# A change to a kernel

A Trainium2 kernel in Tile for eight cores. Each change is traced through the code before it is run; then its result is given, and at the end why.

## The reference

~~~python
import math
import jax, jax.numpy as jnp
from jax import lax
import numpy as np
D_MODEL = 2048
BATCH = 1
SEQ = 256
DEPTH = 1
CHUNK = 64
D_MIX = D_MODEL
D_LRU = D_MIX // 2
N_LRU_HEADS = 8
LRU_HEAD_DIM = D_LRU // N_LRU_HEADS
D_SC = D_MIX - D_LRU
N_SC_GROUPS = 16
SC_GROUP_DIM = D_SC // N_SC_GROUPS
LRU_CONV_W = 4
SC_CONV_W = 3
RG_C = 8.0
D_FF = 5632
EPS = 1e-6
D_IN = 2 * D_LRU + 3 * D_SC
kernel_name = "hybrid_rglru_shortconv_macaron_block"
def rmsnorm(x, g):
    xf = x.astype(jnp.float32)
    y = xf * lax.rsqrt(jnp.mean(xf * xf, axis=-1, keepdims=True) + EPS)
    return (y * g.astype(jnp.float32)).astype(x.dtype)
def swiglu(x, w_gate, w_up, w_down):
    return (jax.nn.silu(x @ w_gate) * (x @ w_up)) @ w_down
def causal_dwconv(x, w, b=None):
    k_w = w.shape[0]
    s = x.shape[1]
    xp = jnp.pad(x, ((0, 0), (k_w - 1, 0), (0, 0)))
    y = xp[:, 0:s] * w[0]
    for k in range(1, k_w):
        y = y + xp[:, k:k + s] * w[k]
    if b is not None:
        y = y + b
    return y
def rg_lru(x, w_r, b_r, w_i, b_i, lam):
    bsz, s, _ = x.shape
    xh = x.reshape(bsz, s, N_LRU_HEADS, LRU_HEAD_DIM)
    r = jax.nn.sigmoid(jnp.einsum('bshd,hde->bshe', xh, w_r) + b_r).reshape(bsz, s, D_LRU)
    i = jax.nn.sigmoid(jnp.einsum('bshd,hde->bshe', xh, w_i) + b_i).reshape(bsz, s, D_LRU)
    log_a = -RG_C * r.astype(jnp.float32) * jax.nn.softplus(-lam.astype(jnp.float32))
    a = jnp.exp(log_a)
    mult = jnp.sqrt(-jnp.expm1(2.0 * log_a))
    b = mult * (i.astype(jnp.float32) * x.astype(jnp.float32))
    def combine(left, right):
        a_l, b_l = left
        a_r, b_r_ = right
        return a_l * a_r, a_r * b_l + b_r_
    _, h = lax.associative_scan(combine, (a, b), axis=1)
    return h.astype(x.dtype)
def setup_float32(seed: int = 0) -> dict:
    key = jax.random.key(0)
    ks = jax.random.split(key, 32)
    f32 = jnp.float32
    def nrm(k, shape, fan_in):
        return jax.random.normal(k, shape, f32) * (fan_in ** -0.5)
    def gain(k, shape):
        return 1.0 + 0.05 * jax.random.normal(k, shape, f32)
    L = DEPTH
    u = jax.random.uniform(ks[20], (L, D_LRU), f32, 0.9, 0.999)
    a0 = u ** (1.0 / RG_C)
    lam = jnp.log(a0) - jnp.log1p(-a0)
    return {
        "x": jax.random.normal(ks[0], (BATCH, SEQ, D_MODEL), f32),
        "ffn1_pre_g": gain(ks[1], (L, D_MODEL)),
        "ffn1_w_gate": nrm(ks[2], (L, D_MODEL, D_FF), D_MODEL),
        "ffn1_w_up": nrm(ks[3], (L, D_MODEL, D_FF), D_MODEL),
        "ffn1_w_down": nrm(ks[4], (L, D_FF, D_MODEL), D_FF),
        "ffn1_post_g": gain(ks[5], (L, D_MODEL)),
        "mix_pre_g": gain(ks[6], (L, D_MODEL)),
        "w_in": nrm(ks[7], (L, D_MODEL, D_IN), D_MODEL),
        "lru_conv_w": nrm(ks[8], (L, LRU_CONV_W, D_LRU), LRU_CONV_W),
        "lru_conv_b": 0.01 * jax.random.normal(ks[9], (L, D_LRU), f32),
        "lru_w_r": nrm(ks[10], (L, N_LRU_HEADS, LRU_HEAD_DIM, LRU_HEAD_DIM), LRU_HEAD_DIM),
        "lru_b_r": 0.01 * jax.random.normal(ks[11], (L, N_LRU_HEADS, LRU_HEAD_DIM), f32),
        "lru_w_i": nrm(ks[12], (L, N_LRU_HEADS, LRU_HEAD_DIM, LRU_HEAD_DIM), LRU_HEAD_DIM),
        "lru_b_i": 0.01 * jax.random.normal(ks[13], (L, N_LRU_HEADS, LRU_HEAD_DIM), f32),
        "lru_lambda": lam,
        "sc_conv_w": nrm(ks[14], (L, SC_CONV_W, D_SC), SC_CONV_W),
        "w_out": nrm(ks[15], (L, D_MIX, D_MODEL), D_MIX),
        "mix_post_g": gain(ks[16], (L, D_MODEL)),
        "ffn2_pre_g": gain(ks[17], (L, D_MODEL)),
        "ffn2_w_gate": nrm(ks[18], (L, D_MODEL, D_FF), D_MODEL),
        "ffn2_w_up": nrm(ks[19], (L, D_MODEL, D_FF), D_MODEL),
        "ffn2_w_down": nrm(ks[21], (L, D_FF, D_MODEL), D_FF),
        "ffn2_post_g": gain(ks[22], (L, D_MODEL)),
    }
def reference_float32(x, ffn1_pre_g, ffn1_w_gate, ffn1_w_up, ffn1_w_down, ffn1_post_g,
              mix_pre_g, w_in, lru_conv_w, lru_conv_b, lru_w_r, lru_b_r, lru_w_i, lru_b_i,
              lru_lambda, sc_conv_w, w_out, mix_post_g,
              ffn2_pre_g, ffn2_w_gate, ffn2_w_up, ffn2_w_down, ffn2_post_g):
    h = x
    for l in range(DEPTH):
        f = swiglu(rmsnorm(h, ffn1_pre_g[l]), ffn1_w_gate[l], ffn1_w_up[l], ffn1_w_down[l])
        h = h + 0.5 * rmsnorm(f, ffn1_post_g[l])
        u = rmsnorm(h, mix_pre_g[l])
        z = u @ w_in[l]
        o = np.cumsum([0, D_LRU, D_LRU, D_SC, D_SC, D_SC]).tolist()
        lru_x = z[..., o[0]:o[1]]
        lru_gate = z[..., o[1]:o[2]]
        sc_b = z[..., o[2]:o[3]]
        sc_c = z[..., o[3]:o[4]]
        sc_x = z[..., o[4]:o[5]]
        xc = causal_dwconv(lru_x, lru_conv_w[l], lru_conv_b[l])
        y_lru = rg_lru(xc, lru_w_r[l], lru_b_r[l], lru_w_i[l], lru_b_i[l], lru_lambda[l])
        y_lru = y_lru * jax.nn.gelu(lru_gate)
        y_sc = sc_b * causal_dwconv(sc_c * sc_x, sc_conv_w[l])
        y = jnp.concatenate([y_lru, y_sc], axis=-1) @ w_out[l]
        h = h + rmsnorm(y, mix_post_g[l])
        f = swiglu(rmsnorm(h, ffn2_pre_g[l]), ffn2_w_gate[l], ffn2_w_up[l], ffn2_w_down[l])
        h = h + 0.5 * rmsnorm(f, ffn2_post_g[l])
    return h
_drawn_inputs = setup_float32
def setup_float32(seed=0):
    import zlib
    import numpy as np
    out = dict(_drawn_inputs(seed))
    spreads = {}
    factors = {'lru_conv_b': 3.309, 'lru_b_r': 64.0, 'lru_b_i': 52.549, 'ffn2_post_g': 3.577}
    for name, (base, spread) in spreads.items():
        noise = np.random.default_rng([zlib.crc32(name.encode()), seed]).standard_normal(out[name].shape)
        drawn = base * np.exp(spread * noise) if base else spread * noise
        out[name] = __import__('jax').numpy.asarray(drawn.astype(out[name].dtype))
    for name, factor in factors.items():
        out[name] = (out[name] * factor).astype(out[name].dtype)
    return out
def setup_inputs():
    return {k: jnp.asarray(v).astype(jnp.bfloat16) for k, v in setup_float32(0).items()}
def reference(**inputs):
    out = reference_float32(**{k: v.astype(jnp.float32) for k, v in inputs.items()})
    return jax.tree.map(lambda v: v.astype(jnp.bfloat16), out)
~~~

## The kernel

This version passes the check below. Parts that the changes do not touch are left out, as marked.

~~~python
import concourse.tile as tile
import concourse.bass as bass
from concourse import mybir
from concourse.masks import make_identity
BF = mybir.dt.bfloat16
F32 = mybir.dt.float32
I32 = mybir.dt.int32
AX = ("core_a", "core_b", "hbm")
A = mybir.ActivationFunctionType
ALU = mybir.AluOpType
EPS = 1e-6
D = 2048
# ... lines 13 to 27 left out
S = 0.41275518 ** 0.5
# ... lines 29 to 31 left out
def kernel(tc, ins, outs):
    nc = tc.nc
    pid = nc.partition_id()
# ... lines 35 to 42 left out
    ):
        def bank(dtype=F32, n=512):
            return pp.tile([128, n], dtype, name="bank", tag="bank")
        def T(name, shape, dtype=F32):
            return tp.tile(shape, dtype, name=name)
        def rsqrt(x, out, name, n):
            y = T("rq_y" + name, [128, n])
            t = T("rq_t" + name, [128, n])
            nc.vector.tensor_scalar(y[:].bitcast(I32), x.bitcast(I32), -0.5, MAGIC, ALU.mult, ALU.add)
            nc.vector.scalar_tensor_tensor(t[:], y[:], S, y[:], ALU.mult, ALU.mult)
            nc.vector.tensor_tensor(t[:], t[:], x, ALU.mult)
            nc.vector.scalar_tensor_tensor(t[:], t[:], C1, t[:], ALU.add, ALU.mult)
            nc.vector.scalar_tensor_tensor(out, t[:], C0, y[:], ALU.add, ALU.mult)
        onesb = cp.tile([128, 128], BF, name="onesb")
        nc.vector.memset(onesb[:], 1.0)
        pre = cp.tile([128, 2], F32, name="pre")
        nc.scalar.activation(pre[:, 0:1], onesb[:, 0:1], A.Silu)
        warm = bank()
        for _ in range(20):
            nc.tensor.matmul(warm[:, 0:128], onesb[:], onesb[:], start=True, stop=True)
        xh = [sp4.tile([128, D], BF, name=f"xh{h}", tag="s4") for h in range(2)]
        xsrc = ins["x"][0]
# ... lines 65 to 67 left out
        grow = cp.tile([16, 128], BF, name="grow")
        nc.scalar.dma_start(out=grow[:], in_=ins["ffn1_pre_g"][0].rearrange("(a b) -> a b", b=128))
        idf = cp.tile([128, 128], F32, name="idf")
        make_identity(nc, idf[:])
        idb = cp.tile([128, 128], BF, name="idb")
        nc.vector.tensor_copy(idb[:], idf[:])
        prow_b = cp.tile([80, 128], BF, name="prow_b")
        nc.gpsimd.memset(prow_b[:], 0.0)
        q = nc.gpsimd
        for i, n in enumerate(("ffn1_post_g", "mix_pre_g", "mix_post_g", "ffn2_pre_g")):
            q.dma_start(out=prow_b[16 * i:16 * i + 16, :], in_=ins[n][0].rearrange("(a b) -> a b", b=128))
        q.dma_start(out=prow_b[64:68, :], in_=ins["lru_conv_w"][0])
        q.dma_start(out=prow_b[68:69, :], in_=ins["lru_conv_b"][:, :])
        q.dma_start(out=prow_b[69:70, :], in_=ins["lru_b_r"][0])
        q.dma_start(out=prow_b[70:71, :], in_=ins["lru_b_i"][0])
        q.dma_start(out=prow_b[71:72, :], in_=ins["lru_lambda"][:, :])
        q.dma_start(out=prow_b[72:75, :], in_=ins["sc_conv_w"][0])
        gprow = cp.tile([8, 256], BF, name="gprow")
        q.dma_start(out=gprow[:], in_=ins["ffn2_post_g"][0].rearrange("(c n) -> c n", n=256))
        flow = []
        def wdma(out, in_, depth):
            i = nc.sync.dma_start(out=out, in_=in_)
            if depth and len(flow) >= depth:
                tc.add_manual_dep(i.ins, flow[-depth].ins.name, mybir.DependencyInfo(mybir.DependencyClass.Sync, mybir.DependencyReason.DATA), reason="short DMA queue")
            flow.append(i)
        wgu = wp.tile([128, 16, 1408], BF, name="wgu")
        wdn = wp.tile([128, 6, D], BF, name="wdn")
        nc.gpsimd.memset(wdn[0:64, 0, :], 0.0)
        def load_gu(f, lo, hi, step, depth=None):
            g = ins[f + "_w_gate"][0].rearrange("(k p) n -> p k n", p=128)
            u = ins[f + "_w_up"][0].rearrange("(k p) n -> p k n", p=128)
            for k in range(lo, hi, step):
                wdma(wgu[:, k:k + step, 0:704], g[:, k:k + step, :], depth)
                wdma(wgu[:, k:k + step, 704:1408], u[:, k:k + step, :], depth)
        def load_dn(f, depth=None):
            s = ins[f + "_w_down"][0]
            wdma(wdn[64:128, 0, :], s[0:64, :], depth)
            m = s[64:704, :].rearrange("(k p) n -> p k n", p=128)
            for c in range(4):
                for a, b in ((0, 3), (3, 5)):
                    wdma(wdn[:, 1 + a:1 + b, 512 * c:512 * c + 512], m[:, a:b, 512 * c:512 * c + 512], depth)
        load_gu("ffn1", 0, 4, 1)
        xo = [sp4.tile([16, D], BF, name=f"xo{h}", tag="s4") for h in range(2)]
        for h in range(2):
            nc.sync.dma_start(out=xo[h][:], in_=xsrc[bass.ds(pid * 16 + 128 * h, 16), :])
        load_gu("ffn1", 4, 16, 1)
        load_dn("ffn1")
        win = cp.tile([128, 16, 5, 128], BF, name="win")
        wi = ins["w_in"][0].rearrange("(k p) (s n) -> p k s n", p=128, s=5)
        wri = cp.tile([128, 2, 128], BF, name="wri")
# ... lines 118 to 129 stand in the diff
        onesd = cp.tile([128, 128], BF, name="onesd")
        nc.gpsimd.memset(onesd[:], 1.0 / D)
        onesf = cp.tile([128, 128], F32, name="onesf")
        nc.gpsimd.memset(onesf[:], 1.0)
        epsm = cp.tile([128, 128], F32, name="epsm")
        nc.gpsimd.memset(epsm[:], EPS / 128)
        hids = [cp.tile([128, 6, 128], BF, name=f"hid{h}") for h in range(2)]
# ... lines 137 to 147 stand in the diff
                s = sems.pop(0)
                n = cc.remote_dma_broadcast_einops(dst, src, remote_sem=s, **kw)
                cc.wait_inc(s, n, acquire=[dst])
            def mm(out, l, r, st, sp_):
                nc.tensor.matmul(out, l, r, start=st, stop=sp_)
            g1pre = cp.tile([128, 16], F32, name="g1pre")
            uT0 = [cp.tile([128, 16, 128], BF, name=f"uT0{h}") for h in range(2)]
            hT = [cp.tile([128, 16, 16], F32, name=f"hT{h}") for h in range(2)]
            pg_ = bank(BF, 1024)
            nc.tensor.transpose(pg_[:, 0:16], grow[:], idb[0:16, 0:16])
            nc.vector.tensor_copy(g1pre[:], pg_[:, 0:16])
            for h in range(2):
                db0 = 0
                for gi, n in enumerate((4, 3, 4, 2, 3)):
                    pt = bank(BF, 1024)
                    for i in range(n):
                        nc.tensor.transpose(pt[:, 128 * i:128 * i + 128], xh[h][:, 128 * (db0 + i):128 * (db0 + i) + 128], idb[:])
                    if gi % 2 == 0:
                        nc.vector.tensor_tensor(uT0[h][:, db0:db0 + n, :], pt[:, 0:128 * n].rearrange("p (a b) -> p a b", a=n), g1pre[:, db0:db0 + n].unsqueeze(2).to_broadcast([128, n, 128]), ALU.mult)
                    else:
                        for i in range(n):
                            nc.scalar.activation(uT0[h][:, db0 + i, :], pt[:, 128 * i:128 * i + 128], A.Copy, scale=g1pre[:, db0 + i:db0 + i + 1])
                    db0 += n
            rb0 = [cp.tile([128, 128], F32, name=f"rb0{h}") for h in range(2)]
            def x_rstd(h):
                junk = sp4.tile([128, D], BF, name="junk", tag="s4")
                ss = T("ss", [128, 2])
                rs = T("rs0", [128, 1])
                nc.scalar.activation(junk[:], xh[h][:], A.Square, accum_out=ss[:, 0:1])
                nc.vector.tensor_scalar(ss[:, 1:2], ss[:, 0:1], 1.0 / D, EPS, ALU.mult, ALU.add)
                rsqrt(ss[:, 1:2], rs[:], "1", 1)
                dg = T("dg", [128, 128])
                nc.vector.tensor_scalar(dg[:], idf[:], rs[:], None, ALU.mult)
                def f():
                    b = bank()
                    mm(b[:, 0:128], onesf[:], dg[:], True, True)
                    nc.vector.tensor_copy(rb0[h][:], b[:, 0:128])
                return f
            pT = cp.tile([128, 80], F32, name="pT")
            g1post, gmpre, gmpost, g2pre = [pT[:, 16 * i:16 * i + 16] for i in range(4)]
            sp = cp.tile([128, 8], F32, name="sp")
            c4, n4 = sp[:, 1:2], sp[:, 2:3]
            dcw = cp.tile([128, 10, 128], BF, name="dcw")
            e16 = cp.tile([128, 16], F32, name="e16")
            bd = cp.tile([128, 128], F32, name="bd")
            rep = cp.tile([8, 16, 8], BF, name="rep")
            gpf = cp.tile([128, 256], F32, name="gpf")
            def params():
                pb = bank(BF, 1024)
                nc.tensor.transpose(pb[:, 0:80], prow_b[:], idb[0:80, 0:80])
                nc.vector.tensor_copy(pT[:], pb[:, 0:80])
                nc.vector.tensor_scalar(g1post, g1post, 0.5, None, ALU.mult)
                nc.scalar.activation(sp[:, 0:1], pT[:, 71:72], A.Softplus, scale=-1.0)
                nc.scalar.activation(sp[:, 3:4], sp[:, 0:1], A.Silu)
                for j, col in enumerate((64, 65, 66, 67, 68, 69, 70, 72, 73, 74)):
                    nc.vector.tensor_scalar(dcw[:, j, :], idf[:], pT[:, col:col + 1], None, ALU.mult)
                nc.vector.tensor_reduce(out=e16[:], in_=idf[:].rearrange("p (t c) -> p t c", c=8), axis=mybir.AxisListType.X, op=ALU.add)
                nc.vector.tensor_scalar(bd[:].rearrange("p (t c) -> p t c", c=8), e16[:].unsqueeze(2).to_broadcast([128, 16, 8]), 1.0 / D, None, ALU.mult)
                nc.vector.tensor_copy(rep[:], idf[0:8, 0:8].unsqueeze(1).to_broadcast([8, 16, 8]))
            def params2():
                nc.vector.tensor_scalar(sp[:, 1:2], sp[:, 0:1], -4.0, None, ALU.mult)
                nc.vector.tensor_scalar(sp[:, 2:3], sp[:, 0:1], 4.0, None, ALU.mult)
                b = bank()
                mm(b[:, 0:256], rep[:].rearrange("k t c -> k (t c)"), gprow[:], True, True)
                nc.vector.tensor_scalar(gpf[:], b[:, 0:256], 0.5, None, ALU.mult)
            def res_x(h):
                px = bank()
                for db in range(16):
                    mm(px[:, 16 * db:16 * db + 16], xo[h][:, 128 * db:128 * db + 128], idb[0:16, 0:16], True, True)
                nc.vector.tensor_copy(hT[h][:], px[:, 0:256].rearrange("p (a b) -> p a b", a=16))
            class Mix:
                def __init__(self):
                    self.ev = []
                def add(self, t, fn):
                    self.ev.append((t, fn))
                    self.ev.sort(key=lambda e: e[0])
# ... lines 224 to 226 left out
                def run(self, fill):
                    for cost, fn in fill:
                        self.due()
                        fn()
                        self.ev = [(t - cost, f) for t, f in self.ev]
                def need(self, e, attr):
                    while not getattr(e, attr):
                        self.wait(max(0.0, self.ev[0][0]))
# ... lines 235 to 237 left out
                def flush(self):
                    while self.ev:
                        self.wait(self.ev[0][0])
            mix = Mix()
            def spin(n):
                b = bank()
                for _ in range(n):
                    mm(b[:, 0:128], onesb[:], onesb[:], True, True)
            class GU:
                def __init__(self, mov, rb, hid):
                    self.mov, self.rb, self.hid, self.b, self.k = mov, rb, hid, None, 0
                def one(self, i, k, first, last):
                    if self.b is None:
                        self.b = [bank() for _ in range(3)]
                    mm(self.b[i // 4][:, 128 * (i % 4):128 * (i % 4) + 128], wgu[:, k, 128 * i:128 * i + 128], self.mov(k), first, last)
                TAIL = 4
                def step(self):
                    k = self.k
                    if k < 16 - self.TAIL:
                        self.k += 1
                        mix.run([(0.066, lambda i=i: self.one(i, k, k == 0 and i % 4 == 0, False)) for i in range(11)])
                        return
                    self.k = 16
                    self.begin()
                    for i in range(11):
                        mix.run([(0.066, lambda k=k: self.one(i, k, False, k == 15 and i in (3, 7, 10))) for k in range(16 - self.TAIL, 16)])
                        if i in (3, 7, 10):
                            self.finish(i)
                def begin(self):
                    self.gm = big.tile([128, 6, 128], F32, name="gm")
                    self.sil = big.tile([128, 6, 128], F32, name="sil")
                def finish(self, i):
                    b = [x[:].rearrange("p (a n) -> p a n", a=4) for x in self.b]
                    gm, sil, hid = self.gm, self.sil, self.hid
                    rb = lambda n, lo=0: self.rb[lo:128].unsqueeze(1).to_broadcast([128 - lo, n, 128])
                    if i == 3:
                        nc.vector.tensor_tensor(gm[:, 0:4, :], b[0], rb(4), ALU.mult)
                        nc.scalar.activation(sil[64:128, 0:4, :], gm[0:64, 0:4, :], A.Silu)
                        nc.scalar.activation(sil[0:64, 1:5, :], gm[64:128, 0:4, :], A.Silu)
                    elif i == 7:
                        nc.vector.tensor_tensor(gm[:, 4:6, :], b[1][:, 0:2, :], rb(2), ALU.mult)
                        nc.vector.tensor_tensor(sil[:, 1:3, :], sil[:, 1:3, :], rb(2), ALU.mult)
                        nc.vector.tensor_tensor(hid[64:128, 0, :], sil[64:128, 0, :], gm[64:128, 5, :], ALU.mult)
                        nc.scalar.activation(sil[64:128, 4:6, :], gm[0:64, 4:6, :], A.Silu)
                        nc.scalar.activation(sil[0:64, 5, :], gm[64:128, 4, :], A.Silu)
                        nc.vector.tensor_tensor(hid[:, 1:3, :], sil[:, 1:3, :], b[1][:, 2:4, :], ALU.mult)
                        nc.vector.tensor_tensor(sil[:, 3:6, :], sil[:, 3:6, :], rb(3), ALU.mult)
                    else:
                        nc.vector.tensor_tensor(hid[:, 3:6, :], sil[:, 3:6, :], b[2][:, 0:3, :], ALU.mult)
            def down_block(c, lhs, w, part, after, split=False, act=(0, 1, 2, 3)):
# ... lines 288 to 295 left out
                def f(i):
                    if i == 0:
                        b[0] = bank()
                    mm(ps(b[0][:]), lhs[i][0](), cols(w[:, lhs[i][1], :]), i == 0, i == n - 1)
                    if i == n - 1:
                        if c not in act:
                            nc.vector.tensor_copy(cols(part[:]), ps(b[0][:]))
                        else:
                            nc.scalar.copy(cols(part[:]), ps(b[0][:]))
                        after(c)
                mix.run([(0.263, lambda i=i: f(i)) for i in range(n)])
            def ffn_lhs(gu):
                return [((lambda k=k: gu.hid[:, k, :]), k) for k in range(6)]
            class Exchange:
                def __init__(self, s, gpost, gpre, offs=None):
# ... lines 311 to 317 stand in the diff
                def piece(self, c):
                    h = self.h
                    bcast(rec[h][:, 512 * c:512 * c + 512], self.part[:, 512 * c:512 * c + 512], rearrange="R (S t) c -> S (R t) c")
                    self.later(c // 3, lambda: self.red(c))
                def red(self, c):
                    h = self.h
                    if c < self.nred:
                        return
                    while self.nred < c:
                        self.red(self.nred)
                    self.nred = c + 1
                    if c == 0:
                        self.red_b = bank()
                    for i in range(4):
                        db = 4 * c + i
# ... lines 333 to 374 stand in the diff
                for i in range(2):
                    nc.gpsimd.tensor_copy(h2c[:, i, :, :], hT[h][:].rearrange("p (c i) t -> p i t c", i=2)[:, i, :, :])
                def tr():
                    b = bank()
                    for i in range(2):
                        nc.tensor.transpose(b[:, 128 * i:128 * i + 128], h2c[:, i].rearrange("p t c -> p (t c)"), idf[:])
                    nc.vector.tensor_copy(hrow[h][:], b[:, 0:256].rearrange("p (j n) -> p j n", j=2))
# ... lines 382 to 388 stand in the diff
                gu[0].step()
                if 2 <= k < 12:
                    gu[1].step()
                if k in side:
                    side[k]()
            gu[1].step()
            gu[1].step()
            for c in range(4):
                down_block(c, ffn_lhs(gu[0]), wdn, ex[0].part, ex[0].piece)
            gu[1].step()
# ... lines 399 to 404 stand in the diff
            load_gu("ffn2", 0, 16, 2, 2)
            xbuf = cp.tile([128, 4 + 256], BF, name="xbuf")
            vbuf = cp.tile([128, 2 + 256], BF, name="vbuf")
# ... lines 408 to 433 stand in the diff
                    q, gz = self.gelu, self.gz
                    nc.vector.scalar_tensor_tensor(q[:], q[:], 1.0 / 0.044715, gz[:], ALU.add, ALU.mult)
                    nc.scalar.activation(q[:], q[:], A.Tanh, scale=0.7978845608028654 * 0.044715)
                def gelu2(self):
                    q, gz = self.gelu, self.gz
                    nc.vector.scalar_tensor_tensor(q[:], q[:], 1.0, gz[:], ALU.add, ALU.mult)
                def conv(self):
                    o = self.o
                    pc = self.zx[:, 128:256]
                    mm(pc, dcw[:, 4, :], onesb[:], True, False)
                    for k in range(4):
                        mm(pc, dcw[:, k, :], xbuf[:, o + k:o + k + 128], False, k == 3)
                    self.xc = T("xc", [128, 128], BF)
                    nc.vector.tensor_copy(self.xc[:], pc)
                def gates(self):
                    h, o = self.h, self.o
                    pg = bank()
                    for j in range(2):
                        mm(pg[:, 128 * j:128 * j + 128], dcw[:, 5 + j, :], onesb[:], j == 0, False)
                    for j in range(2):
                        mm(pg[:, 128 * j:128 * j + 128], wri[:, j, :], self.xc[:], False, j == 1)
                    tri = T("tri", [128, 2, 128])
                    nc.scalar.activation(tri[:].rearrange("p a b -> p (a b)"), pg[:, 0:256], A.Tanh, scale=0.5)
                    a = T("a", [128, 128])
                    a2 = T("a2", [128, 128])
                    th = T("th", [128, 128])
                    nc.scalar.activation(a[:], tri[:, 0, :], A.Exp, scale=c4, bias=c4)
                    nc.scalar.activation(th[:], tri[:, 0, :], A.Tanh, scale=n4, bias=n4)
                    nc.scalar.activation(a2[:], a[:], A.Square)
                    self.tri, self.a, self.a2, self.th = tri, a, a2, th
                def lru1(self):
                    self.bx, self.m2 = T("bx", [128, 128]), T("m2", [128, 128])
                    bx, m2 = self.bx, self.m2
                    nc.vector.scalar_tensor_tensor(bx[:], self.tri[:, 1, :], 1.0, self.xc[:], ALU.add, ALU.mult)
                    nc.vector.scalar_tensor_tensor(m2[:], self.a2[:], 1.0, self.th[:], ALU.add, ALU.mult)
                    nc.vector.tensor_tensor(bx[:], bx[:], m2[:], ALU.mult)
                def lru2(self):
                    h, o = self.h, self.o
                    bx, a = self.bx, self.a
                    rm = T("rm", [128, 128])
                    rsqrt(self.m2[:], rm[:], "128", 128)
                    nc.vector.tensor_tensor(bx[:], bx[:], rm[:], ALU.mult)
                    init = 0.0 if h == 0 else hs[:, 127:128]
                    nc.vector.tensor_tensor_scan(hs[:, o:o + 128], a[:], bx[:], init, ALU.mult, ALU.add)
                    nc.vector.scalar_tensor_tensor(self.y[:, 0, :], self.gelu[:], 0.25, hs[:, o:o + 128], ALU.mult, ALU.mult)
                def c(self):
# ... lines 480 to 486 stand in the diff
                    o = self.o
                    self.zin(4, self.zg[:, 128:256])
                    nc.vector.tensor_tensor(vbuf[:, 2 + o:2 + o + 128], self.zg[:, 128:256], self.cs[:], ALU.mult)
# ... lines 490 to 496 stand in the diff
                    for k in range(3):
                        mm(pv, dcw[:, 7 + k, :], vbuf[:, o + k:o + k + 128], k == 0, k == 2)
                    nc.vector.tensor_tensor(self.y[:, 1, :], pv, self.bs[:], ALU.mult)
                def out(self, e):
                    lhs = [((lambda: self.y[:, 1, :]), 1), ((lambda: self.y[:, 0, :]), 0)]
# ... lines 502 to 508 stand in the diff
            m[0].gate()
            m[0].conv()
            m[0].gelu1()
            ex[1].red(2)
            m[0].c()
            m[0].gates()
            m[0].gelu2()
            m[0].lru1()
            ex[1].red(3)
# ... lines 518 to 528 stand in the diff
            m[1].gate()
            m[1].conv()
            m[1].gelu1()
            m[1].c()
            m[1].gates()
            m[1].gelu2()
            m[1].lru1()
            ex[2].red(0)
            ex[2].red(1)
            m[1].xx()
            ex[2].red(2)
            ex[2].red(3)
            m[1].b()
# ... lines 542 to 566 stand in the diff
                def red(j):
                    if j == 0:
                        st["b"] = bank()
                    b = st["b"]
                    for r in range(8):
                        mm(b[:, 128 * j:128 * j + 128], idb[:], recf[h][:, r, 128 * j:128 * j + 128], r == 0, r == 7)
                    if j == 1:
                        junk = T("junkf", [128, 256], BF)
                        ss = T("ssf", [128, 1])
                        nc.scalar.activation(junk[:], b[:, 0:256], A.Square, accum_out=ss[:])
                        fg = T("fg", [128, 256])
                        nc.vector.tensor_tensor(fg[:], b[:, 0:256], gpf[:], ALU.mult)
                        st["ss"], st["fg"] = ss, fg
                        mix.add(0.4, stat)
                def stat():
                    b = bank()
                    mm(b[:, 0:1], epsm[:], onesf[:, 0:1], True, False)
                    mm(b[:, 0:1], bd[:], st["ss"][:], False, True)
                    ms = T("msf", [128, 2])
                    rsqrt(b[:, 0:1], ms[:, 1:2], "f", 1)
                    ob = T("ob", [128, 256], BF)
                    nc.vector.scalar_tensor_tensor(ob[:], st["fg"][:], ms[:, 1:2], hrow[h][:].rearrange("p j n -> p (j n)"), ALU.mult, ALU.add)
                    bcast(evf[h], ob[:], repeat="R p f -> S p R f")
                    dst = outs[0][0][128 * h:128 * h + 128, :].rearrange("(r t) (c n) -> (t c) r n", r=8, n=256)
                    nc.sync.dma_start(out=dst, in_=evf[h])
                def send(c):
                    if c % 2 == 1:
                        j = c // 2
                        bcast(recf[h][:, :, 128 * j:128 * j + 128], part_[:].rearrange("p (c n) -> p c n", n=256)[:, :, 128 * j:128 * j + 128], rearrange="R (S t) c n -> S (t c) R n")
                        mix.add(4.0 if j == 0 else 3.0, lambda: red(j))
                return send
            for h in range(2):
                part_ = sp4.tile([128, D], BF, name="part", tag="s4")
                snd = final(h, part_)
                for c in range(4):
                    down_block(c, ffn_lhs(gu2[h]), wdn, part_, snd, True, act=(1, 3))
            mix.flush()
~~~

## The check

Each version is built for the chip and then run in the instruction-level simulator with its race detector on. The run must end, and the outputs must be finite and agree with the reference within bounds. A version can fail by a data race, a semaphore race, a deadlock, NaN or inf, wrong values, a read of memory that it has not written, or a refusal by the build. The simulator fills memory that was never written with NaN and refuses most reads of bytes that still belong to an earlier tile. Tile gives a tile its slot at its first write; tiles of one tag take their slots in the order in which the code first writes them, while other ready work may be reordered; a deadlock over slots is found when the kernel is built. The race detector takes semaphore waits and drains, with what follows from them, as order. Queue order serves between TensorE's matmuls and transposes, except in the row-tile case below; on another engine it does not order a compute instruction's write after an earlier compute instruction's read, whatever the distance. It also counts as data races, when nothing orders them, two engines on one PSUM bank and 32-partition quadrant, reads included; two matmuls from different row tiles of one tiling mode into one bank and quadrant; and two Pool instructions in which different Q7 cores both read or both write the same 16 partitions, the cores being counted from each operand's start partition. A wait on an engine's compute instruction covers its earlier compute instructions. Most reads of SBUF or PSUM bytes last written under another tensor's name are refused, padding included.

## Change 1, to the kernel above

~~~diff
--- before.py
+++ after.py
@@ -118,12 +118,12 @@
         nc.sync.dma_start(out=wri[:, 0, :], in_=ins["lru_w_r"][0, 0])
         nc.sync.dma_start(out=wri[:, 1, :], in_=ins["lru_w_i"][0, 0])
         for s in (0, 1, 3, 4, 2):
-            for a, b in ((0, 6), (6, 11), (11, 16)):
-                wdma(win[:, a:b, s, :], wi[:, a:b, s, bass.ds(pid * 128, 128)], 3)
+            for a, b in ((0, 3), (3, 6), (6, 9), (9, 12), (12, 14), (14, 16)):
+                wdma(win[:, a:b, s, :], wi[:, a:b, s, bass.ds(pid * 128, 128)], 4)
         wout = cp.tile([128, 2, D], BF, name="wout")
-        for c in range(2):
+        for c in range(4):
             for a in range(2):
-                wdma(wout[:, a, 1024 * c:1024 * c + 1024], ins["w_out"][0][bass.ds(pid * 128 + 1024 * a, 128), 1024 * c:1024 * c + 1024], 3)
+                wdma(wout[:, a, 512 * c:512 * c + 512], ins["w_out"][0][bass.ds(pid * 128 + 1024 * a, 128), 512 * c:512 * c + 512], 4)
         sel = cp.tile([128, 16], BF, name="sel")
         with nc.allow_low_precision("0/1 matrix"):
             nc.vector.tensor_reduce(out=sel[:], in_=idf[:].rearrange("p (r t) -> p t r", r=8), axis=mybir.AxisListType.X, op=ALU.add)
@@ -137,11 +137,12 @@
         for h in range(2):
             nc.gpsimd.memset(hids[h][0:64, 0, :], 0.0)
         rec = [cp.tile([128, D], BF, name=f"rec{h}") for h in range(2)]
-        ev = [cp.tile([128, 8, 16, 16], BF, name=f"ev{h}") for h in range(2)]
-        rbx = [cp.tile([128, 8, 16], F32, name=f"rbx{h}") for h in range(2)]
+        ev = [cp.tile([128, 8, 288], BF, name=f"ev{h}") for h in range(2)]
+        evx = [t[:, :, 0:256].rearrange("p r (a t) -> p r a t", t=16) for t in ev]
+        rbx = [t[:, :, 256:288].bitcast(F32) for t in ev]
         recf = [t[:].rearrange("p (r n) -> p r n", r=8) for t in rec]
-        evf = [t[:].rearrange("p r a t -> p r (a t)") for t in ev]
-        shared = [t[:] for t in rec + ev + rbx]
+        evf = [t[:, :, 0:256] for t in ev]
+        shared = [t[:] for t in rec + ev]
         with tc.collective(replica_groups=G, shared_outs=shared, sems=36) as cc, tc.manual_schedule(engines={mybir.EngineType.PE, mybir.EngineType.Pool, mybir.EngineType.Activation, mybir.EngineType.DVE}):
             sems = list(cc.sems)
             def bcast(dst, src, **kw):
@@ -311,7 +312,7 @@
                     self.s, self.h, self.gpost, self.gpre, self.offs = s, s % 2, gpost, gpre, offs
                     self.part = sp4.tile([128, D], BF, name="part", tag="s4")
                     self.red_b, self.nred = None, 0
-                    self.sent_u = self.sent_r = False
+                    self.sent_u = False
                 def later(self, i, fn):
                     if self.offs:
                         mix.add(self.offs[i], fn)
@@ -333,42 +334,61 @@
                         mm(self.red_b[:, 16 * db:16 * db + 16], rec[h][:, 128 * db:128 * db + 128], sel[:], True, True)
                     if c == 3:
                         r = self.red_b[:, 0:256]
-                        self.sq = T("sq", [128, 16, 16], BF)
-                        nc.scalar.activation(self.sq[:].rearrange("p a t -> p (a t)"), r, A.Square)
+                        self.sq = T("sq", [128, 3, 16, 16], BF)
+                        nc.scalar.activation(self.sq[:, 0].rearrange("p a t -> p (a t)"), r, A.Square)
                         self.rg = T("rg", [128, 16, 16])
                         nc.vector.tensor_tensor(self.rg[:], r.rearrange("p (a t) -> p a t", a=16), self.gpost.unsqueeze(2).to_broadcast([128, 16, 16]), ALU.mult)
+                        nc.scalar.activation(self.sq[:, 2], self.rg[:], A.Square)
+                        nc.vector.scalar_tensor_tensor(self.sq[:, 1], hT[h][:], 2.0, self.rg[:], ALU.mult, ALU.mult)
                         self.later(2, self.stat1)
-                def rstd(self, sq, out):
-                    b = bank()
-                    mm(b[:, 0:16], epsm[:], onesf[:, 0:16], True, False)
-                    for a in range(16):
-                        mm(b[:, 0:16], onesd[:], sq[:, a, :], False, a == 15)
-                    rsqrt(b[:, 0:16], out, "16", 16)
                 def stat1(self):
                     h = self.h
+                    b = bank()
+                    mean(b[:, 0:16], self.sq[:, 0], True)
+                    b2 = bank()
+                    for i in range(2):
+                        for a in range(16):
+                            mm(b2[:, 16 * i:16 * i + 16], onesd[:], self.sq[:, 1 + i, a, :], i == 0 and a == 0, i == 1 and a == 15)
                     rs = T("rs", [128, 16])
-                    self.rstd(self.sq, rs[:])
+                    rsqrt(b[:, 0:16], rs[:], "16", 16)
+                    rsb = rs[:].unsqueeze(1).to_broadcast([128, 16, 16])
                     t1 = T("t1", [128, 16, 16])
-                    nc.vector.tensor_tensor(t1[:], self.rg[:], rs[:].unsqueeze(1).to_broadcast([128, 16, 16]), ALU.mult)
+                    v = T("v", [128, 16])
+                    us = T("us", [128, 288], BF)
+                    def send(j):
+                        lo, hi = (0, 128) if j == 0 else (128, 288)
+                        bcast(ev[h][:, :, lo:hi], us[:, lo:hi], repeat="R p f -> S p R f")
+                    def gain(j):
+                        sl = slice(8 * j, 8 * j + 8)
+                        nc.vector.tensor_tensor(us[:, 128 * j:128 * j + 128].rearrange("p (a t) -> p a t", t=16), hT[h][:, sl, :], self.gpre[:, sl].unsqueeze(2).to_broadcast([128, 8, 16]), ALU.mult)
+                    nc.vector.tensor_tensor(t1[:], self.rg[:], rsb, ALU.mult)
+                    nc.vector.tensor_tensor(v[:], b2[:, 16:32], rs[:], ALU.mult)
                     nc.vector.tensor_tensor(hT[h][:], t1[:], hT[h][:], ALU.add)
-                    us = T("us", [128, 16, 16], BF)
-                    for j in range(2):
-                        sl = slice(8 * j, 8 * j + 8)
-                        nc.vector.tensor_tensor(us[:, sl, :], hT[h][:, sl, :], self.gpre[:, sl].unsqueeze(2).to_broadcast([128, 8, 16]), ALU.mult)
-                        bcast(ev[h][:, :, sl, :].rearrange("p r a t -> p r (a t)"), us[:, sl, :].rearrange("p a t -> p (a t)"), repeat="R p f -> S p R f")
+                    nc.vector.tensor_tensor(v[:], v[:], b2[:, 0:16], ALU.add)
+                    gain(0)
+                    send(0)
+                    nc.vector.tensor_tensor(v[:], v[:], rs[:], ALU.mult)
+                    gain(1)
+                    nc.vector.tensor_tensor(v[:], v[:], hms[h][:], ALU.add)
+                    rsqrt(v[:], us[:, 256:288].bitcast(F32), "16", 16)
+                    send(1)
                     self.sent_u = True
-                    self.later(3, self.hsq)
-                def hsq(self):
-                    self.sq2 = T("sq2", [128, 16, 16], BF)
-                    nc.scalar.activation(self.sq2[:], hT[self.h][:], A.Square)
-                    self.later(4, self.stat2)
-                def stat2(self):
-                    rs = T("rs2", [128, 16])
-                    self.rstd(self.sq2, rs[:])
-                    bcast(rbx[self.h][:], rs[:], repeat="R p f -> S p R f")
-                    self.sent_r = True
                     if self.s >= 2:
-                        hrow_prep(self.h)
+                        hrow_prep(h)
+            def mean(out, sq, eps):
+                if eps:
+                    mm(out, epsm[:], onesf[:, 0:16], True, False)
+                for a in range(16):
+                    mm(out, onesd[:], sq[:, a, :], a == 0 and not eps, a == 15)
+            hms = [cp.tile([128, 16], F32, name=f"hms{h}") for h in range(2)]
+            def res_ms(h, at=0.8):
+                sq = T("hsq", [128, 16, 16], BF)
+                nc.scalar.activation(sq[:], hT[h][:], A.Square)
+                def f():
+                    b = bank()
+                    mean(b[:, 0:16], sq[:], True)
+                    nc.vector.tensor_copy(hms[h][:], b[:, 0:16])
+                mix.add(at, f)
             hrow = [cp.tile([128, 2, 128], F32, name=f"hrow{h}") for h in range(2)]
             def hrow_prep(h):
                 h2c = big.tile([128, 2, 16, 8], F32, name="h2c")
@@ -382,7 +402,7 @@
                 mix.add(6.0, tr)
             gu = [GU(lambda k, h=h: uT0[h][:, k, :], rb0[h][:], hids[h]) for h in range(2)]
             xr = [x_rstd(h) for h in range(2)]
-            ex = [Exchange(0, g1post, gmpre, (3.5, 2.4, 0.8, 2.0, 0.6))]
+            ex = [Exchange(0, g1post, gmpre, (3.5, 3.2, 1.0))]
             side = {5: params, 7: xr[0], 8: xr[1], 11: params2}
             gu[0].step()
             for k in range(1, 13):
@@ -399,6 +419,8 @@
             res_x(0)
             res_x(1)
             nc.scalar.activation(sp[:, 4:5], gu[1].sil[:, 5, 0:1], A.Exp)
+            res_ms(0)
+            res_ms(1, 2.0)
             ex.append(Exchange(1, g1post, gmpre))
             for c in range(4):
                 down_block(c, ffn_lhs(gu[1]), wdn, ex[1].part, ex[1].piece)
@@ -408,26 +430,27 @@
             hs = cp.tile([128, 256], F32, name="hs")
             nc.gpsimd.memset(xbuf[:, 0:3], 0.0)
             nc.gpsimd.memset(vbuf[:, 0:2], 0.0)
+            def rt(v):
+                return v.rearrange("p (r t) -> p r t", t=16)
             class Mixer:
                 def __init__(self, h):
                     self.h, self.o = h, 128 * h
                     self.y = T("y", [128, 2, 128], BF)
-                    self.rb = rbx[h][:].rearrange("p r t -> p (r t)")
+                    self.rb = rbx[h]
                 def zin(self, s, out):
-                    mix.run([(0.066, lambda k=k: mm(out, win[:, k, s, :], ev[self.h][:, :, k, :], k == 0, k == 15)) for k in range(16)])
+                    mix.run([(0.066, lambda k=k: mm(out, win[:, k, s, :], evx[self.h][:, :, k, :], k == 0, k == 15)) for k in range(16)])
                 def x(self):
                     o = self.o
                     self.zx = bank()
                     mix.need(ex[self.h], "sent_u")
                     self.zin(0, self.zx[:, 0:128])
-                    mix.need(ex[self.h], "sent_r")
-                    nc.vector.tensor_tensor(xbuf[:, 3 + o:3 + o + 128], self.zx[:, 0:128], self.rb, ALU.mult)
+                    nc.vector.tensor_tensor(rt(xbuf[:, 3 + o:3 + o + 128]), rt(self.zx[:, 0:128]), self.rb, ALU.mult)
                 def gate(self):
                     self.zg = bank()
                     self.zin(1, self.zg[:, 0:128])
                     gz = T("gz", [128, 128])
                     q = T("gq", [128, 128])
-                    nc.vector.tensor_tensor(gz[:], self.zg[:, 0:128], self.rb, ALU.mult)
+                    nc.vector.tensor_tensor(rt(gz[:]), rt(self.zg[:, 0:128]), self.rb, ALU.mult)
                     nc.scalar.activation(q[:], gz[:], A.Square)
                     self.gelu, self.gz = q, gz
                 def gelu1(self):
@@ -480,7 +503,7 @@
                     self.zc = bank()
                     self.zin(3, self.zc[:, 0:128])
                     rb2 = T("rb2", [128, 128])
-                    nc.scalar.activation(rb2[:], self.rb, A.Square)
+                    nc.scalar.activation(rt(rb2[:]), self.rb, A.Square)
                     self.cs = T("cs", [128, 128])
                     nc.vector.tensor_tensor(self.cs[:], self.zc[:, 0:128], rb2[:], ALU.mult)
                 def xx(self):
@@ -490,7 +513,7 @@
                 def b(self):
                     self.zin(2, self.zc[:, 128:256])
                     self.bs = T("bs", [128, 128])
-                    nc.vector.tensor_tensor(self.bs[:], self.zc[:, 128:256], self.rb, ALU.mult)
+                    nc.vector.tensor_tensor(rt(self.bs[:]), rt(self.zc[:, 128:256]), self.rb, ALU.mult)
                 def sc(self):
                     o = self.o
                     pv = self.zx[:, 256:384]
@@ -502,7 +525,7 @@
                     for c in range(4):
                         down_block(c, lhs, wout, e.part, e.piece)
             m = [Mixer(0), Mixer(1)]
-            mix.need(ex[0], "sent_r")
+            mix.need(ex[0], "sent_u")
             m[0].x()
             ex[1].red(0)
             ex[1].red(1)
@@ -518,11 +541,11 @@
             m[0].xx()
             ex[1].stat1()
             m[0].lru2()
-            ex[1].hsq()
             m[0].b()
             m[0].sc()
             spin(32)
-            ex[1].stat2()
+            res_ms(0)
+            res_ms(1)
             m[1].x()
             ex.append(Exchange(2, gmpost, g2pre))
             m[0].out(ex[2])
@@ -542,25 +565,23 @@
             ex[2].stat1()
             nc.scalar.activation(sp[:, 5:6], m[1].a2[:, 0:1], A.Silu)
             m[1].lru2()
-            ex[2].hsq()
             m[1].sc()
             spin(24)
-            ex.append(Exchange(3, gmpost, g2pre, (3.5, 2.4, 0.8, 2.0, 0.6)))
-            gu2 = [GU(lambda k, h=h: ev[h][:, :, k, :], rbx[h][:].rearrange("p r t -> p (r t)"), hids[h]) for h in range(2)]
-            for k in range(12):
+            ex.append(Exchange(3, gmpost, g2pre, (3.5, 3.2, 1.0)))
+            rb2 = [cp.tile([128, 128], F32, name=f"rb2{h}") for h in range(2)]
+            gu2 = [GU(lambda k, h=h: evx[h][:, :, k, :], rb2[h][:], hids[h]) for h in range(2)]
+            for k in range(13):
                 gu2[0].step()
                 if k == 1:
                     m[1].out(ex[3])
-                    ex[2].stat2()
                 if k == 6:
                     load_dn("ffn2", 3)
-                if k >= 8:
-                    mix.need(ex[3], "sent_u")
-                    gu2[1].step()
-            mix.need(ex[2], "sent_r")
-            gu2[0].step()
-            mix.need(ex[3], "sent_r")
-            while gu2[1].k < 16:
+                if k == 11:
+                    nc.scalar.copy(rt(rb2[0][:]), rbx[0])
+            mix.need(ex[3], "sent_u")
+            for k in range(13):
+                if k == 11:
+                    nc.scalar.copy(rt(rb2[1][:]), rbx[1])
                 gu2[1].step()
             def final(h, part_):
                 st = {}
~~~

### Trace

1. Diff hunks in order.
 - `win` loads: six k-pieces per `s`, depth 4; `wout`: four 512-column pieces, depth 4.
 - `ev` grows to [128, 8, 288] bf16. `evx`, `rbx`, `evf` become views of it, and `shared` loses the rbx tiles.
 - `Exchange`: `sent_r` goes, `sq` becomes [128, 3, 16, 16], `hsq`/`stat2` go, and `stat1` sends the rstd packed behind `us`. New: `mean`, `hms`, `res_ms`.
 - `offs` becomes (3.5, 3.2, 1.0); `res_ms` is called before ex[1].
 - Mixer: `rt` views, `self.rb = rbx[h]`.
 - Main order: `hsq`/`stat2` calls go, `res_ms` twice.
 - Second FFN: `rb2` tiles in `cp`, and gu2[1] runs after gu2[0].

2. Loads. (0,3)…(12,14),(14,16) cover 16 k-tiles, so 5×6 = 30 DMAs. For `wout`, c = 0..3 times 512 covers 2048. `flow[-4]` exists because the ffn1 loads precede. Every byte read is still loaded.

3. Views. A row of `ev` is 288×2 = 576 bytes. Columns 256:288 are 64 bytes, 16 fp32 at byte 512, and the row pitch is 144 words, so every start is 4-byte aligned. `evx` has shape [128, 8, 16, 16], so `evx[h][:, :, k, :]` gives (r t) as before. `rt` turns 128 columns into [8, 16] in the same order as `rbx`. All later dims stay inside a partition row.

4. Semaphores. `sems=36`, with one `pop` per `bcast`. Earlier: 4×(4+2+1)+6 = 34. Now: 4×(4+2)+6 = 30. Each is used once, so none is reused.

5. Is `hT` written before the new read in `red(3)`? That is ex[0] with offset 3.2. `piece(3)` runs inside the last `f`, before its 0.263 is subtracted, so 2.937 remains. `gu[1].step()` then runs 44 matmuls at 0.066 = 2.904, and its last `due` is at 2.838. About 0.033 remains when `res_x(0)` is written, so the read comes after it. The body of `due` is left out; the events are times counted down.

6. Is `hms[0]` written before `ex[0].stat1`? After `res_ms(0)` the event is at 0.8, and that of `res_ms(1, 2.0)` at 2.0. In ex[1]'s `down_block`, `red(3)` fires at 0.263 and adds stat1 at +1.0. At 1.052 the `hms[0]` event is due; stat1 comes at 1.315. `hms[1]` follows at about 2.1, well before the explicit `ex[1].stat1()`. Second round: both events at 0.8 fire during `m[1].x`, whose `zin` runs 16×0.066 = 1.056, or in the following `out`, before `ex[2].stat1`. `hT[0]` and `hT[1]` are both updated by then.

7. Two `hsq` tiles are live at once in `tp`. Does the pool have two slots? `xr = [x_rstd(h) for h in range(2)]` writes two `dg` tiles before either `f` reads one, so the pool of the passing code likely has two per tag. The third and fourth `hsq` follow both first reads.

8. PSUM groups. `mean` with eps starts on the epsm matmul, and `a == 0 and not eps` is false afterwards. In b2 only i=0, a=0 has start. The Trainium skill's PSUM page says that start clears the bits of the whole bank, so columns 16:32 are overwritten at i=1, a=0 and accumulate from there. No second start follows in b2. The vector ops on b2 have one PSUM input each.

9. Values. sq[:,1] = 2·h·rg and sq[:,2] = rg². Thus b2[0:16] is the cross term and b2[16:32] is mean(rg²). `v` = (mean(rg²)·rs + cross)·rs + hms, which is mean((h + rg·rs)²) + EPS. Both terms that use `hT` use the old one: `red(3)` reads it before stat1's update, and `hms` was taken before it. Rounding of the bf16 squares averages over 2048 terms.

10. `us`. `gain(0)` and `gain(1)` write 0:256, and rsqrt writes 256:288 before `send(1)` reads 128:288. The first send reads 0:128 only. The fp32 bits travel as bf16; a low half may look like a bf16 NaN. A DMA without a cast moves bytes, and every arithmetic read uses the fp32 view. Whether the simulator inspects a copied value for finiteness is not shown, so this stays as a risk.

11. Cross-core overwrite of `ev[0]` by ex[2]. A core sends ex[2] pieces only after `m[0].out`. Those depend on `y`, hence on every `zin` and every read of `rb` (x, gate, c, b). A peer sends its new `ev` only after red has used the pieces of all cores. For the final `evf`, pieces depend on `hid`, hence on `rb2` and so on the copy from `rbx`. `rec[h]` is likewise rewritten only after peers have received the u that followed its reads. The chain holds without the removed rbx broadcast.

12. Readers of `rbx`. `mix.need(ex[0], "sent_u")` and the explicit `ex[1].stat1()` precede the Mixers; `sent_u` is set after `send(1)`, whose `wait_inc` acquires columns 128:288. For gu2[0] the copy is at k == 11, and `finish` first reads `rb2` in the 13th step. gu2[1] has the same shape after `need(ex[3])`. The local `rb2` in `c` is a separate name in `tp`.

13. `later(c // 3)` indexes 0,0,0,1 and stat1 uses 2, which fits three offsets. `hrow_prep(0)` adds `tr` at 6.0; `ex[3].stat1` comes near 3.55 + 3.2 + 1.0 = 7.7, so the first h2c is read before the second is written even with one slot.

14. Banks. In gu2[0]: three held, one down bank, `red_b`, `b`, `b2` make seven, with `tr`'s short-lived. The pool's bank count is left out. The old order had two GUs, six banks, open together here, so long-term demand falls.

15. Space. Per slot of `tp`: sq +1024, us +64, v +64, rs2 −64, and hsq replaces sq2. `cp` gains 1024 for rb2 and 128 for hms; ev's growth equals the removed rbx. With two slots this is about 3.3 KiB. The pool lines are left out, so no total is formed.

16. Weighing. No certain fault found. The riskiest new access is stat1's read of `hms[0]`, closed by the 0.8 event that fires before 1.315, together with `red(3)`'s read of `hT`, closed by 2.838 < 2.937. The remaining doubts are unseen space and the fp32 bits carried as bf16. A pass is forecast.

Verdict before the run: it passes the check (chance of passing: 73 in 100).

### Result

The version produced NaN or inf.

~~~text
concourse.bass_interp.WorkerFailure: Worker process crashed during simulation: 3 (exit code 1)
Worker 3 raised bass_rust.NonfiniteError: us_998 has 128 nan elements, 0.625%
~~~

## Trying a fix

Step 10 left this open. 128 NaN in 0.625% means 20480 elements, 128 by 160: `us[:, 128:288]` in `send(1)`. One per partition fits one token's fp32 low half read as bf16. The repair must send whole fp32 words, keeping the packing and full precision.

~~~diff
--- before.py
+++ after.py
@@ -358,5 +358,5 @@
                     def send(j):
                         lo, hi = (0, 128) if j == 0 else (128, 288)
-                        bcast(ev[h][:, :, lo:hi], us[:, lo:hi], repeat="R p f -> S p R f")
+                        bcast(ev[h][:, :, lo:hi].bitcast(F32), us[:, lo:hi].bitcast(F32), repeat="R p f -> S p R f")
                     def gain(j):
                         sl = slice(8 * j, 8 * j + 8)
~~~

The sends move 64 and 80 words per row over the same bytes. In the fp32 view the rstd words are genuine values, and a pair of finite bf16 values takes its exponent from the upper one, so it is finite. Bounds 0, 128 and 288 are even. Counts and space stay. The new risk is a bitcast remote destination, an untried form here; a later race or value fault may also still be hidden. A pass is more likely. Chance of passing: 76 in 100.

The patched version passed the check.

The run confirms that the fp32 view of both sides passes the check; the patched version was not run on a chip. The patch only quiets the check: the same bytes move to the same places, in the same two sends and with the same order, so no overlap, packing or precision is given up. The bitcast remote destination, named as a risk, is accepted. The printed code shows no other broadcast that carries fp32 bits as bf16.

## Why change 1 failed

The elements that the broadcast reads are tested in the dtype of that read: the failing and the passing run differ only in the dtype in which the broadcast's two sides are viewed. Before the change `rs` went to `rbx` as fp32.

On a chip only the checker objects: the Trainium skill's DMA page calls the default operation memcpy and ties casts to differing dtypes, and both sides here are bf16 (not run).

The trace in hindsight. Step 10 found the place and let it go: "a low half may look like a bf16 NaN", then "Whether the simulator inspects a copied value for finiteness is not shown". The check as stated already fails a version by NaN or inf, so the dtype in which the moved tile is read deserved weight.

The odds were also never computed. Of 65536 low halves, 254 are NaN patterns, about 1 in 258. Each core sends 4 exchanges × 16 tokens = 64 such words, and eight cores send 512, so about two hits are expected if the low bits are spread evenly. The risk was likely, not remote.

Step 16 then listed "the fp32 bits carried as bf16" as a remaining doubt but ranked the `hms[0]` read above it. Three other counts hold on recounting: 30 semaphores, 2.838 against 2.937, and 1.052 against 1.315. Step 13's 7.7 for `ex[3].stat1` is slightly high: `piece(3)` runs before its last 0.263 is subtracted, as step 5 says, so the start is 3.29 rather than 3.55 and the sum about 7.5. That is still after `tr` at 6.0, so the step's conclusion stands. The patched version keeps the space that step 15 left without a total, and passes.

To carry over. When a change packs fp32 words into a tile declared bf16, check what each low half reads as in the dtype of every access that moves it, and multiply the 1-in-258 chance of a NaN pattern by the number of words moved. Moving the tile through an fp32 view on both sides avoids it.
